# A change to a kernel

A Trainium2 kernel in Tile. Each change is traced through the code before it is run; then its result is given, and at the end why.

## The inputs

From the reference program:

~~~python
D_MODEL = 1024
BATCH = 1
SEQ = 512
DEPTH = 1
GRID_W = 64
CTX_LEN = 256
N_MIXERS = 2
EPS = 1e-6
GLA_HEADS = 4
GLA_KDIM = D_MODEL // 2
GLA_VDIM = D_MODEL
GLA_KHEAD = GLA_KDIM // GLA_HEADS
GLA_VHEAD = GLA_VDIM // GLA_HEADS
GLA_GATE_RANK = 16
GLA_GATE_NORM = 16.0
GLA_CHUNK = 64
POOL_WINDOWS = (2, 4, 8, 16)
POOL_GROUP = D_MODEL // len(POOL_WINDOWS)
N_EXPERTS = 16
N_EXPERT_GROUPS = 4
EXPERTS_PER_GROUP = N_EXPERTS // N_EXPERT_GROUPS
TOP_K = 2
D_EXPERT = D_MODEL // 2
kernel_name = 'hybrid_gla_pool_moe_prefix_dit'
_drawn_inputs = setup_inputs
def setup_inputs(seed: int = 0) -> dict:
    key = jax.random.key(seed)
    ks = jax.random.split(key, 24)
    n_gla = len(range(0, DEPTH, N_MIXERS))
    n_pool = len(range(1, DEPTH, N_MIXERS))
    f32 = jnp.float32
    def nrm(k, shape, fan):
        return jax.random.normal(k, shape, f32) * (fan ** -0.5)
    def rnd(k, shape, s):
        return jax.random.normal(k, shape, f32) * s
    return {
        'x': rnd(ks[0], (BATCH, SEQ, D_MODEL), 1.0),
        'c': rnd(ks[1], (BATCH, D_MODEL), 1.0),
        'ctx': rnd(ks[2], (BATCH, CTX_LEN, D_MODEL), 1.0),
        'c_ctx': rnd(ks[3], (D_MODEL,), 1.0),
        'norm1_g': 1.0 + rnd(ks[4], (DEPTH, D_MODEL), 0.02),
        'norm2_g': 1.0 + rnd(ks[5], (DEPTH, D_MODEL), 0.02),
        'w_mod': 0.5 * nrm(ks[6], (DEPTH, D_MODEL, 6 * D_MODEL), D_MODEL),
        'b_mod': rnd(ks[7], (DEPTH, 6 * D_MODEL), 0.02),
        'gla_w_in': nrm(ks[8], (n_gla, D_MODEL, 2 * GLA_KDIM + 2 * GLA_VDIM), D_MODEL),
        'gla_w_gate_a': nrm(ks[9], (n_gla, 2, D_MODEL, GLA_GATE_RANK), D_MODEL),
        'gla_w_gate_b': nrm(ks[10], (n_gla, 2, GLA_GATE_RANK, GLA_KDIM), GLA_GATE_RANK),
        'gla_b_gate': rnd(ks[11], (n_gla, 2, GLA_KDIM), 0.1),
        'gla_norm_g': 1.0 + rnd(ks[12], (n_gla, GLA_VHEAD), 0.02),
        'gla_w_out': nrm(ks[13], (n_gla, GLA_VDIM, D_MODEL), GLA_VDIM),
        'pool_w': nrm(ks[14], (n_pool, len(POOL_WINDOWS), POOL_GROUP, POOL_GROUP), POOL_GROUP),
        'pool_b': rnd(ks[15], (n_pool, len(POOL_WINDOWS), POOL_GROUP), 0.02),
        'pool_scale': 1.0 + rnd(ks[16], (n_pool, D_MODEL), 0.1),
        'w_router': nrm(ks[17], (D_MODEL, N_EXPERTS), D_MODEL),
        'b_router': rnd(ks[18], (N_EXPERTS,), 0.01),
        'w_gate_e': nrm(ks[19], (DEPTH, N_EXPERTS, D_MODEL, D_EXPERT), D_MODEL),
        'w_up_e': nrm(ks[20], (DEPTH, N_EXPERTS, D_MODEL, D_EXPERT), D_MODEL),
        'w_down_e': nrm(ks[21], (DEPTH, N_EXPERTS, D_EXPERT, D_MODEL), D_EXPERT),
        'final_g': 1.0 + rnd(ks[22], (D_MODEL,), 0.02),
    }
def setup_inputs(seed=0):
    import zlib
    import numpy as np
    out = dict(_drawn_inputs(seed))
    spreads = {}
    factors = {'c_ctx': 2.894,
     'norm1_g': 3.648,
     'gla_b_gate': 3.54,
     'gla_norm_g': 18.005,
     'final_g': 7.833,
     'norm2_g': 8.0,
     'b_router': 6.634}
    for name, (base, spread) in spreads.items():
        noise = np.random.default_rng([zlib.crc32(name.encode()), seed]).standard_normal(out[name].shape)
        drawn = base * np.exp(spread * noise) if base else spread * noise
        out[name] = jnp.asarray(drawn.astype(out[name].dtype))
    for name, factor in factors.items():
        out[name] = (out[name] * factor).astype(out[name].dtype)
    return out
~~~

## The kernel

This version passes the check below. Parts that the changes do not touch are left out, as marked.

~~~python
from contextlib import ExitStack
import concourse.bass as bass
import concourse.tile as tile
from concourse import mybir
from concourse._compat import with_exitstack
from concourse.masks import make_identity
F32 = mybir.dt.float32
F32R = mybir.dt.float32r
BF16 = mybir.dt.bfloat16
I32 = mybir.dt.int32
U8 = mybir.dt.uint8
AF = mybir.ActivationFunctionType
OP = mybir.AluOpType
AX = mybir.AxisListType
PSUM = bass.MemoryType.PSUM
P = 128
D = 1024
T = 512
TC = 256
NT = T // P
H = 4
EPS = 1e-6
GN = 1.0 / 16.0
QS = 128.0 ** -0.5
NE = 16
DE = 512
@with_exitstack
def dit_kernel(ctx: ExitStack, tc: tile.TileContext, I, out):
    nc = tc.nc
    V, S, G, PE = nc.vector, nc.scalar, nc.gpsimd, nc.tensor
    pool = lambda **k: ctx.enter_context(tc.tile_pool(**k))
# ... lines 32 to 38 left out
    def bank(p=None):
        p = p or pa
        return p.tile([P, 512], F32, tag="bk", name="bk")
    def mm3(o, ah, al, bh, bl, first, last):
        PE.matmul(o, ah, bh, start=first, stop=False)
        PE.matmul(o, ah, bl, start=False, stop=False)
        return PE.matmul(o, al, bh, start=False, stop=last)
    def split(hi, lo, full):
        S.copy(hi, full)
        return V.tensor_sub(lo, full, hi.bitcast(F32))
    S.preload_act_table_set("natural_log_exp_and_others")
    glctx = ExitStack()
    hctx = ExitStack()
    gl = glctx.enter_context(tc.tile_pool(name="gl", bufs=1))
    htc_pool = hctx.enter_context(tc.tile_pool(name="htc", bufs=1, side="right"))
    unit = lambda n, w=2048, dt=F32: gl.tile([P, w], dt, name=n)
    glt = lambda n, shape, dt=F32: gl.tile([P] + shape, dt, name=n)
    QQ, AA, A1 = unit("QQ", 4096), unit("AA", 4096), unit("A1")
    B = [unit("B0", 4096), cst.tile([P, 2048], F32, name="B1")]
    E0, F0 = unit("E0"), unit("F0")
    jk = gl.tile([P, 256], BF16, name="jk")
    KK = unit("KK", 4096)
    A = [KK[:, :2048], A1, QQ[:, :2048]]
# ... lines 62 to 65 left out
    raw = gl.tile([32, P], F32, name="raw")
# ... lines 67 to 69 left out
    ident = cst.tile([P, P], F32, name="ident")
# ... lines 71 to 78 left out
    wk = [stg.tile([P, 4, 512], F32, tag="st", name="st") for _ in range(2)]
    CH = [(0, 1), (1, 1), (2, 2), (4, 2), (6, 2)]
    wmA = []
    def load_mod(ch):
        k0, nk = CH[ch]
        wmA.append([wmb[ch][:, s * 1024:s * 1024 + 1024] if nk == 1 else wmb[(2 * ch - 2 + s) % 6] for s in range(2)])
        for s in range(2):
            wmA[ch][s] = wmA[ch][s].rearrange("p (k n) -> p k n", k=8)
            nc.sync.dma_start(wmA[ch][s], wm[:, :, s * 1024 + k0 * P:s * 1024 + (k0 + nk) * P])
        if ch != 1:
            k0 -= k0 % 2
            nc.sync.dma_start(wk[k0 // 4][:, k0 % 4:k0 % 4 + 2], win[:, k0:k0 + 2, 512:1024])
# ... lines 91 to 95 left out
    S.activation(sg, cc, AF.Exp, scale=-1.0)
# ... lines 97 to 103 left out
    def polish(y, v, t, n):
        for _ in range(n):
            V.tensor_mul(t, y, y)
            V.scalar_tensor_tensor(t, t, -0.5, v, op0=OP.mult, op1=OP.mult)
            V.scalar_tensor_tensor(y, t, 1.5, y, op0=OP.add, op1=OP.mult)
    epsc = cst.tile([P, 1], F32, name="epsc")
    V.memset(epsc, EPS)
    def rsqrt(y, ss, n, inv, tag, bias=EPS, act=True, between=None):
        v, t = (rs.tile([P, n], F32, tag=tag + x, name="rs" + x) for x in "vt")
        V.tensor_scalar(v, ss, inv, bias, op0=OP.mult, op1=OP.add)
        if act:
            l = rs.tile([P, n], F32, tag=tag + "l", name="rsl")
            S.activation(l, ss, AF.Ln, scale=inv, bias=epsc if bias is EPS else bias)
            S.activation(y, l, AF.Exp, scale=-0.5)
            if between:
                between()
            polish(y, v, t, 1)
        else:
            h = rs.tile([P, n], I32, tag=tag + "h", name="rsh")
# ... lines 123 to 128 left out
    fh, fl = (htl.tile([P, 6, T], F32R, name=n) for n in ("fh", "fl"))
    fx = htl.tile([P, 2, 2, T], F32R, name="fx")
    HK = (0, 1, 2, 3, 4, 6)
# ... lines 132 to 138 left out
    ng = cst.tile([P, 2], F32, name="ng")
    V.tensor_scalar(ng, vecs[:, 24:26], 0.5, None, op0=OP.mult)
    sh1, a1 = glt("sh1", [8, 2]), glt("a1", [8, 2])
    hhc, hlc = ([f[:, kt] for kt in range(8)] for f in (htc_pool.tile([P, 8, TC], F32R, name=n) for n in ("hhc", "hlc")))
# ... lines 143 to 146 left out
        for kt in range(8):
# ... lines 148 to 180 left out
    for ch, (k0, nk) in enumerate(CH):
        if ch:
            modulate(ch)
        for kt in range(k0, k0 + nk):
            for v, (hh, hl) in enumerate(((hhl, hll), (hhc, hlc))):
                f = xT[1 - v][:, kt]
                V.tensor_scalar(f, f, a1[:, kt, v:v + 1], sh1[:, kt, v:v + 1], op0=OP.mult, op1=OP.add)
                split(hh[kt], hl[kt], f)
    mrd = dram.tile([8, 512], F32, name="mrd")
    h2d = dram.tile([T, D], F32, name="h2d")
    accd = dram.tile([T + P, D], F32, name="accd")
# ... lines 192 to 195 left out
    def mod2(stage):
        h_, kt = divmod(m2[0], 8)
# ... lines 198 to 203 left out
        st = stage if stage is not None else stg.tile([P, 4, 512], F32, tag="st", name="st")
# ... lines 205 to 210 left out
    def mod2_row(h_):
        pm = bank()
        for c4 in range(4):
            PE.matmul(pm[32 * c4:32 * c4 + 32, :], ones32, m2[1 + h_][:, c4], start=True, stop=True, tile_position=(0, 32 * c4))
        V.tensor_add(mrow, mrow, pm)
        for c4 in range(4):
            G.dma_start(mrd[4 * h_ + c4:4 * h_ + c4 + 1, :], mrow[32 * c4:32 * c4 + 1, :])
    bg = []
    def adv(b):
        while b > 0 and bg:
            c = next(bg[0], None)
            if c is None:
                bg.pop(0)
            else:
                b -= c
    def load_w(src, k0):
        t = stg.tile([P, 4, 512], F32, tag="st", name="st")
        nc.sync.dma_start(t, src[:, k0:k0 + 4])
        return t
    cvs = [[cst.tile([P, 2, 512], F32R, name=n + str(k)) for n in ("wh", "wl")] for k in range(2)]
    cv2 = [gl.tile([P, 2, 512], F32R, name=n + "2") for n in ("wh", "wl")]
# ... lines 232 to 234 left out
    def conv(st):
        w = cvs.pop(0)
        cvs.append(w)
        if halves[0]:
            for k in range(2):
                S.copy(w[0][:, k], st[:, k])
                mark[0] = V.tensor_sub(w[1][:, k], st[:, k], w[0][:, k].bitcast(F32))
        else:
            mark[0] = split(w[0], w[1], st)
        return w
    def proj(col, lat_w, ctx_t, lat_t, sts=None, budget=0.0, mods=()):
        nl = 4 if (lat_w or lat_t) else 0
        ps = [bank() for _ in range(nl + (2 if ctx_t else 0))]
        for u in range(2):
            st = sts[u] if sts else load_w(win[:, :, col:col + 512], 4 * u)
            for k2 in range(2):
                wh, wl = conv(st[:, 2 * k2:2 * k2 + 2])
                for k in range(2):
                    kt = 4 * u + 2 * k2 + k
                    for n in range(nl):
                        if lat_w:
                            mm3(ps[n], wh[:, k, n * P:(n + 1) * P], wl[:, k, n * P:(n + 1) * P],
                                hhl[kt], hll[kt], kt == 0, kt == 7)
                        else:
                            mm3(ps[n], hhl[kt][:, n * P:(n + 1) * P], hll[kt][:, n * P:(n + 1) * P],
                                wh[:, k], wl[:, k], kt == 0, kt == 7)
                    for n in range(2 if ctx_t else 0):
                        mm3(ps[nl + n], hhc[kt][:, n * P:(n + 1) * P], hlc[kt][:, n * P:(n + 1) * P],
                            wh[:, k], wl[:, k], kt == 0, kt == 7)
                adv(budget)
# ... lines 265 to 270 left out
    KV, QV = (a.rearrange("p (h s t) -> p h s t", h=4, s=2) for a in (KK, QQ))
    KF, KB, QB, QF = KV[:, :, 0], KV[:, :, 1], QV[:, :, 0], QV[:, :, 1]
# ... lines 273 to 303 left out
    lz = [gl.tile([P, 768], F32R, name="lz0"), cv2[1].rearrange("p k n -> p (k n)")[:, 0:768]]
# ... lines 305 to 313 left out
    AV = AA.rearrange("p (z h t) -> p z h t", z=2, h=4)
    gtmp = E0.rearrange("p (s n) -> p s n", s=4)
    slot = [0]
    def gate(ps, dst, sh):
        tmp = gtmp[:, slot[0] % 4]
        slot[0] += 1
        if sh is not None:
            tmp = tmp.rearrange("p (a n) -> p a n", a=sh)
        S.activation(tmp, ps, AF.Abs)
        S.activation(tmp, tmp, AF.Exp, scale=-1.0)
        S.activation(tmp, tmp, AF.Ln, bias=1.0)
        V.scalar_tensor_tensor(dst, ps, 0.0, tmp, op0=OP.min, op1=OP.subtract)
# ... lines 326 to 343 left out
    def scans():
        for h in range(H):
            V.tensor_tensor_scan(GFc[:, h], smask, GFc[:, h], 0.0, op0=OP.mult, op1=OP.add)
            V.tensor_tensor_scan(GBc[:, h, 0:256], GBc[:, h, 0:256], smask, 0.0, op0=OP.add, op1=OP.mult)
            yield 0.7
# ... lines 349 to 356 left out
    def ctx_keys():
        V.tensor_scalar(tot16, GFc[:, :, 255], GN, None, op0=OP.mult)
        for h in range(H):
            S.activation(ec[:, 0, h], GFc[:, h], AF.Exp, scale=-GN, bias=tot16[:, h:h + 1])
        S.activation(ec[:, 1], GBc[:, :, 0:TC], AF.Exp, scale=GN)
        for z in range(2):
            for n in range(2):
                pt = bank(pb)
                for h in range(H):
                    PE.transpose(pt[:, h * P:(h + 1) * P], ec[:, z, h, n * P:(n + 1) * P], ident)
                V.tensor_mul(kcd[:, z, n], pt, kc[:, n])
                yield 0.6
# ... lines 369 to 380 left out
    def lvl_ps(Kt, Qt, off, w):
        ps = bank(pb)
        pv = ps[:, 0:8 * w].rearrange("p (a c i) -> p a c i", a=2, c=4)
        for a in range(2):
            for c in range(4):
                for q4 in range(4):
                    j0 = c * P + 32 * q4
                    i0 = c * P + (off(q4))
                    PE.matmul(pv[32 * q4:32 * q4 + 32, a, c], Kt(q4, a, j0), Qt(q4, a, i0),
                              start=True, stop=True, tile_position=(0, 32 * q4))
        return pv
    def both(v, h, t0, m):
        a = v[:, h, 0, t0:t0 + 32]
        return bass.AP(tensor=a.tensor, offset=a.offset, ap=[list(a.ap[0]), [2 * m, 16 // m], [512 + m, 2], [1, m]])
    EL = [E0, A1]
# ... lines 396 to 453 left out
    def row0():
        mod2_row(0)
        yield 0.5
# ... lines 457 to 469 left out
    srg = srp.tile([P, 4, 1024], F32, name="srg")
    half = lambda t, k: t[:, k * 1024:(k + 1) * 1024].rearrange("p (h e) -> p h e", h=4)
    SF = [half(A1, 0), half(AA, 0), half(AA, 2), half(F0, 0)]
    SB = [half(F0, 1), half(AA, 3), half(AA, 1), half(A1, 1)]
# ... lines 474 to 511 left out
    adv(1e9)
    tc.keep_in_program_order(S.preload_act_table_set("natural_log_exp_and_others"))
    wo = I["gla_w_out"][0].rearrange("(k p) n -> p k n", p=P)
    wou = [load_w(wo[:, :, 0:512], 4 * u) for u in range(2)]
    wou.append(B[1].rearrange("p (k n) -> p k n", k=4))
    nc.sync.dma_start(wou[2], wo[:, 0:4, 512:1024])
    for c in range(4):
        og = srg[:, c]
        ss = rs.tile([P, 4], F32, tag="oss", name="oss")
        rr = rs.tile([P, 4], F32, tag="orr", name="orr")
# ... lines 522 to 552 left out
    NO = 3
    su = [sm.tile([P, 2048], F32, name="su%d" % k) for k in range(9)]
    R = lambda n, shape, dt=F32: rt.tile([P] + shape, dt, name=n)
    NX, NY = 3, 2
    g1b = R("g1b", [D])
    xgb = [mo.tile([P, D], F32, tag="xg", name="xg", bufs=NX) for _ in range(NX)]
# ... lines 559 to 562 left out
    raw2 = rt.tile([24, P], F32, name="raw2")
# ... lines 564 to 569 left out
    n2b = mo.tile([P, D], F32, tag="t4", name="n2b", bufs=NY)
# ... lines 571 to 589 left out
    for kt in range(8):
# ... lines 591 to 595 left out
    PART = {"a": (0, 1), "b": (2, 3), "d": (4, 5)}
    wts = [{} for _ in range(NE)]
    def load_unit(u, e, s, hs=None):
        t = u[s] if s in u else free.pop(0)
        if t is None:
            t = stg.tile([P, 2048], F32, tag="st", name="st")
# ... lines 602 to 605 left out
        w = w[0, e] if isinstance(e, int) else w[0, bass.ds(e, 1)].rearrange("a k n -> (a k) n")
        h = range(kk) if hs is None else hs
        d = nc.sync.dma_start(t.rearrange("p (k n) -> p k n", k=kk)[:, h.start:h.stop],
                              w.rearrange("(k p) n -> p k n", p=P)[:, kk * v + h.start:kk * v + h.stop])
        if len(dmas) >= 3 and not isinstance(e, int):
            back = 2 if hs is not None or len(dmas) >= 88 else 3
            tc.add_manual_dep(d.ins, dmas[-back].ins.name, mybir.DependencyInfo(mybir.DependencyClass.Sync, mybir.DependencyReason.DATA), reason="queue depth")
        dmas.append(d)
        u[s] = t
    def load_part(u, e, part):
        for s in PART[part]:
            load_unit(u, e, s)
    def release(u, *us):
        free.extend(u.pop(s) for s in us)
        pump()
# ... lines 621 to 624 left out
    plg = pb.tile([P, 4, P], F32, tag="bk", name="plg")
    def oproj(ps, n, w, k, kt):
        mm3(ps, hhl[kt][:, n * P:(n + 1) * P], hll[kt][:, n * P:(n + 1) * P], w[0][:, k], w[1][:, k], kt == 0, kt == 7)
    def x1part(ps, n, hf, eng):
        sl = slice(hf * 512, hf * 512 + 512)
        xr = xrb[n]
        nc.sync.dma_start(xr, I["x"][0, n * P:(n + 1) * P, sl])
        V.tensor_mul(x1[:, n, sl], ps, g1b[:, sl])
        eng.tensor_add(x1[:, n, sl], x1[:, n, sl], xr)
        S.activation(mo.tile([P, 512], BF16, tag="ohx", name="jk2", bufs=NO), x1[:, n, sl], AF.Square, accum_out=ss2[:, n, hf:hf + 1])
    def turn(n, hf, eng=None):
        pt = bank().rearrange("p (k t) -> p k t", k=4)
        for k in range(4):
            kt = 4 * hf + k
            PE.transpose(pt[:, k], x1[:, n, kt * P:(kt + 1) * P], ident)
        x1T[n] = mo.tile([P, DE], F32, tag="he", name="he", bufs=3).rearrange("p (k t) -> p k t", k=4)
        (V.tensor_copy if eng is V else S.copy)(x1T[n], pt)
    def logits(n, hf):
        for k in range(4):
            o, own = (plg3[32 * k:32 * k + 32], True) if n == 3 else (plg[32 * k:32 * k + 32, n], False)
            PE.matmul(o, wra[:, 4 * hf + k], x1T[n][:, k], start=own and hf == 0, stop=n > 1 and hf == 1, tile_position=(0, 32 * k))
# ... lines 646 to 649 left out
    wou.append(load_w(wo[:, :, 512:1024], 4))
    load_part(wts[0], 0, "a")
    load_part(wts[0], 0, "b")
    for k2 in range(4):
        w = first[k2] if k2 < 2 else wconv(2 * k2)
        if k2 == 3:
            with tc.issue_after(mark[0].ins):
                V.scalar_tensor_tensor(a2b, a2b, 1.0, n2b, op0=OP.add, op1=OP.mult)
        for k in range(2):
            for n in range(4):
                oproj(ps[n], n, w, k, 2 * k2 + k)
    load_part(wts[1], 1, "a")
    for n in range(4):
        x1part(ps[n], n, 0, G)
    ps = [bank() for _ in range(4)]
    V.tensor_scalar(ss2[:, :, 2:3], ss2[:, :, 0:1], 1.0 / D, EPS, op0=OP.mult, op1=OP.add)
    w = [wconv(8), wconv(10)]
    load_part(wts[0], 0, "d")
    cvs.append([fx[:, 0], fx[:, 1]])
    ea = [wts[0][x].rearrange("p (k n) -> p k n", k=4)[:, 2 * k2:2 * k2 + 2] for k2 in range(2) for x in PART["a"]]
    for g in range(4):
        for n in range(4):
# ... lines 672 to 680 left out
    NS = 2
    ND = NE - NS
    CAPS = [128] * NS + [192, 160, 128, 128, 112, 88, 80, 64, 64, 64, 64, 64, 32, 32]
# ... lines 684 to 726 left out
    NTL = len(tiles)
# ... lines 728 to 731 left out
    def ln_exp(n):
        V.tensor_scalar(rsv[:, n:n + 1], ss2[:, n, 1:2], 1.0 / D, ss2[:, n, 2:3], op0=OP.mult, op1=OP.add)
        S.activation(rstd2[:, n:n + 1], ss2[:, n, 1:2], AF.Ln, scale=1.0 / D, bias=ss2[:, n, 2:3])
        S.activation(rstd2[:, n:n + 1], rstd2[:, n:n + 1], AF.Exp, scale=-0.5)
    def refine(n):
        y, v, t = rstd2[:, n:n + 1], rsv[:, n:n + 1], lss
        V.tensor_scalar(t, y, y, v, op0=OP.mult, op1=OP.mult)
        V.tensor_scalar(t, t, -0.5, 1.5, op0=OP.mult, op1=OP.add)
        V.tensor_mul(y, y, t)
    def scaled(n, eng, *hs):
        if h2[n] is None:
            h2[n] = mo.tile([P, D], F32, tag="t4", name="h2", bufs=NY) if n < 3 else xgb[0]
        for h in hs:
            sl = slice(h * 512, h * 512 + 512)
            eng.tensor_mul(h2[n][:, sl], x1[:, n, sl], a2b[:, sl])
    def normed(n):
        V.scalar_tensor_tensor(h2[n], h2[n], rstd2[:, n:n + 1], sh2b, op0=OP.mult, op1=OP.add)
        nc.sync.dma_start(h2d[n * P:(n + 1) * P, :], h2[n])
    def second(n):
        x1part(ps[n], n, 1, V)
        nc.sync.dma_start(accd[n * P:(n + 1) * P, :], x1[:, n])
    def project(n, *ks):
        for kt in ks or range(4, 8):
            oproj(ps[n], n, w[kt // 2], kt % 2, kt)
    def score(n):
        PE.matmul(pf[n // 3][:, n], lgT[:, n * P:(n + 1) * P], sel16, start=True, stop=True)
    def add_bias(n):
        V.scalar_tensor_tensor(lg[:, n], pf[n // 3][:, n], rstd2[:, n:n + 1], lb, op0=OP.mult, op1=OP.add)
# ... lines 760 to 791 left out
    lgT = mo.tile([P, DE], F32, tag="he", name="he", bufs=3)
# ... lines 793 to 809 left out
    def warm(n):
        pw = bank(pb)
        for k in range(n):
            PE.matmul(pw, hhl[0][:, 0:P], hhl[0], start=k == 0, stop=k == n - 1)
# ... lines 814 to 836 left out
    V.tensor_reduce(gm, gr, axis=AX.X, op=OP.max)
    V.tensor_tensor(gr, gr, gm.unsqueeze(2).to_broadcast([P, 4, 4]), op=OP.is_equal)
    grb = gr.rearrange("p t g -> p (t g)").unsqueeze(2).to_broadcast([P, 16, 4])
    ohs = R("ohs", [4, NE], BF16)
    V.scalar_tensor_tensor(ohs.rearrange("p t (g e) -> p (t g) e", g=4), rk16, 1.5, grb, op0=OP.is_lt, op1=OP.mult)
    pp = bank(pb)[:, 0:5 * NE].rearrange("p (t e) -> p t e", t=5)
    PE.matmul(pp[:, 0:4], tri, ohs, start=True, stop=False)
    for t in range(3):
        PE.matmul(pp[:, t + 1:4], ones, ohs[:, t].unsqueeze(1).to_broadcast([P, 3 - t, NE]), start=False, stop=t == 2)
    for t in range(4):
        PE.matmul(pp[:, 4], ones, ohs[:, t], start=t == 0, stop=t == 3)
    zm = R("zm", [4, NE])
    cnt = R("cnt", [NE])
    V.scalar_tensor_tensor(zm, pp[:, 0:4], 1.0, ohs, op0=OP.add, op1=OP.mult)
    warm(2)
    hot = mo.tile([P, DE], F32, tag="he", name="hot", bufs=3).rearrange("p (t s) -> p t s", t=4)
    big1 = mo.tile([P, D], F32, tag="t4", name="big1", bufs=NY)
    for t in range(4):
        hotl = V.tensor_scalar(hot[:, t], iot[:, 0:P], zm[:, t, 0:1], rstd2[:, t:t + 1], op0=OP.is_equal, op1=OP.mult)
    def collect(k4):
        pt = bank().rearrange("p (k t) -> p k t", k=4)
        full = mo.tile([P, DE], F32, tag="he", name="full", bufs=3).rearrange("p (k t) -> p k t", k=4)
        for k in range(4):
            kt = 4 * k4 + k
            for t in range(4):
                m = PE.matmul(pt[:, k], x1[:, t, kt * P:(kt + 1) * P], hot[:, t], start=t == 0, stop=t == 3)
        for k in range(4):
            kt = 4 * k4 + k
            S.activation(full[:, k], pt[:, k], AF.Identity, scale=m2T[:, 8 + kt:9 + kt], bias=m2T[:, kt:kt + 1])
        return full, m
    collected = [collect(k4) for k4 in range(2)]
    ctx2.close()
    load_part(wts[1], 1, "b")
    load_part(wts[1], 1, "d")
    V.tensor_copy(cnt, pp[:, 4])
    gix, gix2, gsl = R("gix", [NTL], I32), R("gix2", [NTL], I32), R("gsl", [NTL])
    pis, ixf = R("pis", [NTL, 7]), R("ixf", [NTL])
    def index_of(c0, tiles, pos, vals, wide=False, two=False):
        n = len(tiles)
        cs = slice(c0, c0 + n)
        pi = bank()[:, 0:9 * n].rearrange("p (e v) -> p e v", v=9)
        pj = bank()[:, 0:9 * n].rearrange("p (e v) -> p e v", v=9) if two else pi
        hs = []
        for j, (e, o, w) in enumerate(tiles):
            h = mo.tile([P, 4, P], BF16, tag="ohx", name="ohx", bufs=NO)
            hs.append(h)
            it = iot[:, o:o + P] if w > 64 else (iot2 if w > 32 else iot4)[:, o // P]
            if two or wide:
                V.tensor_tensor(h, it.unsqueeze(1).to_broadcast([P, 4, P]), pos(e).unsqueeze(2).to_broadcast([P, 4, P]), op=OP.is_equal)
            else:
                for t in range(4):
                    V.tensor_scalar(h[:, t], it, pos(e)[:, t:t + 1], None, op0=OP.is_equal)
            m = 2 if two else 9
            for t in range(4):
                PE.matmul(pi[:, j, 0:m], h[:, t], vals(e)[:, t, 0:m], start=t == 0, stop=t == 3)
        x = ixf[:, cs]
        V.scalar_tensor_tensor(x, pi[:, :, 1], pid[:, 1:2], pid[:, 0:1].to_broadcast([P, n]), op0=OP.mult, op1=OP.add)
        def gates_of():
            q = pis[:, cs]
            V.tensor_copy(q, pj[:, :, 2:9])
            g = lambda s: q[:, :, s]
            for s in (0, 3):
                V.tensor_add(g(s), g(s), g(s + 1))
                V.tensor_add(g(s), g(s), g(s + 2))
            V.tensor_sub(g(3), g(3), g(0))
            V.tensor_mul(g(3), g(3), g(6))
            return V.tensor_add(gsl[:, cs], g(3), g(0))
        def second_part():
            for j, (e, _, _) in enumerate(tiles):
                for t in range(4):
                    PE.matmul(pj[:, j, 2:9], hs[j][:, t], vals(e)[:, t, 2:9], start=t == 0, stop=t == 3)
            return gates_of()
        if two:
            return V.tensor_add(gix[:, cs], pi[:, :, 0], x), second_part
        V.tensor_add(x, pi[:, :, 0], x)
        V.tensor_copy(gix[:, cs], x)
        quad = [int(w <= 32) for _, _, w in tiles]
        j0 = 0
        for j in range(1, n + 1):
            if j == n or quad[j] != quad[j0]:
                a = quad[j0]
                V.tensor_scalar(gix2[:, c0 + j0:c0 + j], ixf[:, c0 + j0:c0 + j], 2.0 + 2 * a, top[:, a:a + 1], op0=OP.mult, op1=OP.add)
                j0 = j
        return gates_of()
    vals = lambda e: rv[:, :, e]
    with tc.issue_after(collected[1][1].ins):
        last, rest = index_of(0, tiles[0:NS], lambda e: zm[:, :, e], vals, two=True)
    ctx2 = ExitStack()
    ctx2.enter_context(tc.issue_after(hotl.ins))
    cd = cnt[:, NS:NE]
    b3 = lambda a: a[:, 0:ND * ND].rearrange("p (a b) -> p a b", a=ND)
    rke, eidf, eid = R("rke", [NE]), R("eidf", [ND]), R("eid", [ND], I32)
    V.memset(rke[:, 0:NS], 0.0)
    f_, e_ = cd.unsqueeze(1).to_broadcast([P, ND, ND]), cd.unsqueeze(2).to_broadcast([P, ND, ND])
    V.tensor_tensor(b3(big2), f_, e_, op=OP.is_equal)
    V.tensor_tensor(b3(big1), f_, e_, op=OP.is_gt)
    V.tensor_mul(b3(big2), b3(big2), tlt[:, NS:NE, NS:NE])
    V.tensor_add(b3(big1), b3(big1), b3(big2))
    V.tensor_reduce(rke[:, NS:NE], b3(big1), axis=AX.X, op=OP.add)
    perm = R("perm", [ND, ND])
    V.tensor_tensor(perm, iof[:, 0:ND].unsqueeze(2).to_broadcast([P, ND, ND]),
                    rke[:, NS:NE].unsqueeze(1).to_broadcast([P, ND, ND]), op=OP.is_equal)
    V.tensor_mul(b3(big2), perm, iof[:, NS:NE].unsqueeze(1).to_broadcast([P, ND, ND]))
    V.tensor_reduce(eidf, b3(big2), axis=AX.X, op=OP.add)
    last = eidl = V.tensor_copy(eid, eidf)
    ctx2.close()
    for n in (2, 3):
        with tc.issue_after(eidl.ins):
            scaled(n, V, 0, 1)
            normed(n)
    zk, zp = R("zk", [4, ND]), R("zp", [4, ND])
    with tc.issue_after(last.ins):
        oh = R("oh", [2, 4, NE])
        for k in range(2):
            V.scalar_tensor_tensor(oh[:, k].rearrange("p t (g e) -> p (t g) e", g=4), rk16, float(k), grb, op0=OP.is_equal, op1=OP.mult)
    with tc.issue_after(last.ins):
        last = V.scalar_tensor_tensor(zk, oh[:, 1, :, NS:NE], 1024.0, zm[:, :, NS:NE], op0=OP.mult, op1=OP.add)
    def ranked():
        zz = big1[:, 0:4 * ND * ND].rearrange("p (t a b) -> p t a b", t=4, a=ND)
        V.tensor_mul(zz, zk.unsqueeze(2).to_broadcast([P, 4, ND, ND]), perm.unsqueeze(1).to_broadcast([P, 4, ND, ND]))
        V.tensor_reduce(zk, zz, axis=AX.X, op=OP.add)
        V.tensor_scalar(rv[:, :, NS:NE, 8], zk, 1000.0, None, op0=OP.is_gt)
        V.scalar_tensor_tensor(zp, rv[:, :, NS:NE, 8], -1024.0, zk, op0=OP.mult, op1=OP.add)
    def weights():
        wsel, wsum, gate = big2[:, 256:384].rearrange("p (k t e) -> p k t e", k=2, t=4), R("wsum", [4]), R("gate", [2, 4])
        G.tensor_mul(wsel, oh, sc.unsqueeze(1).to_broadcast([P, 2, 4, NE]))
        for n in (8, 4, 2, 1):
            G.tensor_add(wsel[:, :, :, 0:n], wsel[:, :, :, 0:n], wsel[:, :, :, n:2 * n])
        wk = wsel[:, :, :, 0]
        G.tensor_add(wsum, wk[:, 0], wk[:, 1])
        with tc.issue_after(last.ins):
            V.reciprocal(wsum, wsum)
        G.tensor_mul(gate, wk, wsum.unsqueeze(1).to_broadcast([P, 2, 4]))
        gsp = R("gsp", [2, 3, 4], BF16)
        for s in range(3):
            G.tensor_copy(gsp[:, :, s], gate)
            if s < 2:
                G.tensor_sub(gate, gate, gsp[:, :, s])
        S.copy(rv[:, :, :, 2:8], gsp.rearrange("p k s t -> p t (k s)").unsqueeze(2).to_broadcast([P, 4, NE, 6]))
        S.copy(rv[:, :, 0:NS, 8], oh[:, 1, :, 0:NS])
    halves[0] = False
    g2b = g1b
    nc.scalar.dma_start(g2b, rowb(3))
    fh, fl = (f.rearrange("p k t -> p (k t)") for f in (fh, fl))
    slots = [1, 0, 1]
    parts = lambda d, A: d.rearrange("r (a n) -> (r a) n", a=A)
    def gather(xg, src, idx, n):
        G.indirect_dma_start(out=xg, out_offset=None, in_=src, in_offset=bass.IndirectOffsetOnAxis(ap=idx, axis=0),
                             bounds_check=n - 1, oob_is_err=False)
    def scatter_add(dst, idx, y, n, err=True):
        G.indirect_dma_start(out=dst, out_offset=bass.IndirectOffsetOnAxis(ap=idx, axis=0), in_=y, in_offset=None,
                             bounds_check=n - 1, oob_is_err=err, compute_op=OP.add)
    def xbuf():
        slots[2] += 1
        return xgb[(slots[2] - 1) % NX]
    def areas():
        k = slots[0]
        slots[0] += 1
        return [f[:, (k % 2) * 1024:(k % 2) * 1024 + 1024] for f in (fh, fl)]
    def heareas():
        k = slots[1]
        slots[1] += 1
        return [f[:, 2048 + (k % 2) * 512:2560 + (k % 2) * 512] for f in (fh, fl)]
    class Tile_:
        def __init__(s, c, w):
            s.w = w
            s.idx, s.gs = gix[0:w, c:c + 1], gsl[0:w, c:c + 1]
            s.xg = xbuf()[0:w]
            gather(s.xg, h2d[:, :], s.idx, T)
        def xT(s):
            s.xh, s.xl = [f.rearrange("p (k t) -> p k t", k=8)[:, :, 0:s.w] for f in areas()]
            for k4 in range(2):
                pt = bank().rearrange("p (k t) -> p k t", k=4)
                for k in range(4):
                    kt = 4 * k4 + k
                    PE.transpose(pt[:, k, 0:s.w], s.xg[:, kt * P:(kt + 1) * P], ident[0:s.w, 0:s.w])
                sl = slice(4 * k4, 4 * k4 + 4)
                s.mark0 = split(s.xh[:, sl], s.xl[:, sl], pt[:, :, 0:s.w])
            s.pg, s.pu = bank()[0:s.w], bank()[0:s.w]
        def gu(s, kt, k, gw, uw):
            for o, (wh, wl) in ((s.pg, gw), (s.pu, uw)):
                s.last = mm3(o, s.xh[:, kt], s.xl[:, kt], wh[:, k], wl[:, k], kt == 0, kt == 7)
        def act(s):
            s.he = mo.tile([P, DE], F32, tag="he", name="he", bufs=3)[0:s.w]
            S.activation(s.he, s.pg, AF.Silu)
            V.tensor_mul(s.he, s.he, s.pu)
        def tr(s):
            s.hh, s.hl = [f.rearrange("p (k t) -> p k t", k=4)[:, :, 0:s.w] for f in heareas()]
            pt = bank(pb).rearrange("p (k t) -> p k t", k=4)[:, :, 0:s.w]
            for k in range(4):
                PE.transpose(pt[:, k], s.he[:, k * P:(k + 1) * P], ident[0:s.w, 0:s.w])
            split(s.hh, s.hl, pt)
            s.py = [bank()[0:s.w], bank()[0:s.w]]
        def dn(s, kt, w):
            for a in range(2):
                mm3(s.py[a], s.hh[:, kt], s.hl[:, kt], w[0][:, a], w[1][:, a], kt == 0, kt == 3)
        def store(s):
            s.y = y = mo.tile([P, D], F32, tag="t4", name="y", bufs=NY)[0:s.w]
            for a in range(2):
                sl = slice(a * 512, a * 512 + 512)
                s.mark = V.scalar_tensor_tensor(y[:, sl], s.py[a], s.gs, g2b[0:s.w, sl], op0=OP.mult, op1=OP.mult)
        def scatter(s):
            scatter_add(accd[:, :], s.idx, s.y, T + P)
    class First(Tile_):
        def __init__(s, c, w):
            s.w = w
            s.idx, s.gs = gix[0:w, c:c + 1], gsl[0:w, c:c + 1]
        def xT(s):
            s.pg, s.pu = bank(), bank()
        def gu(s, kt, k, gw, uw):
            for o, w in ((s.pg, gw), (s.pu, uw)):
                PE.matmul(o, collected[kt // 4][0][:, kt % 4], w[:, k], start=kt == 0, stop=kt == 7)
    class Part:
        def __init__(s, c, w):
            s.idx, s.gs, s.late, s.mark = gix2[:, c:c + 1], gsl[:, c:c + 1], None, None
            s.w, s.A = w, P // w
            s.n, s.nk = D // s.A, 8 // s.A
            s.xg = xbuf()
            gather(s.xg[:, 0:s.n], parts(h2d, s.A), s.idx, s.A * T)
        def xT(s):
            pt = bank()
            for k in range(s.nk):
                PE.transpose(pt[:, k * P:(k + 1) * P], s.xg[:, k * P:(k + 1) * P], ident)
            xr = s.xg[:, 512:512 + s.n]
            V.tensor_copy(xr, pt[:, 0:s.n])
            s.xr = xr.rearrange("p (k a t) -> p k a t", k=s.nk, a=s.A)
            s.p = bank()[:, 0:s.n]
        def groups(s, o, l, r, first, last):
            for a in range(s.A):
                PE.matmul(o[s.w * a:s.w * a + s.w], l, r(a), start=first, stop=last, tile_position=(0, s.w * a))
        def gu(s, kt, k, gw, uw):
            c = lambda a: a * s.n % 512
            s.groups(s.p, s.xr[:, kt % s.nk, kt // s.nk], lambda a: (gw, uw)[2 * a // s.A][:, k, c(a):c(a) + s.n], kt == 0, kt == 7)
        def act(s):
            s.he = mo.tile([P, DE], F32, tag="he", name="he", bufs=3)
            S.copy(s.he[:, 0:s.n], s.p)
        def tr(s):
            pt = bank(pb)
            for k in range(s.nk):
                PE.transpose(pt[:, k * P:(k + 1) * P], s.he[:, k * P:(k + 1) * P], ident)
            pt = pt[:, 0:s.n].rearrange("p (k a t) -> p k a t", k=s.nk, a=s.A)
            s.hr = s.he[:, 0:s.n // 2].rearrange("p (k a t) -> p k a t", k=s.nk, a=s.A // 2)
            S.activation(s.hr, pt[:, :, 0:s.A // 2], AF.Silu)
            V.tensor_mul(s.hr, s.hr, pt[:, :, s.A // 2:s.A])
            s.py = bank()[:, 0:s.n]
        def dn(s, kt, w):
            s.groups(s.py, s.hr[:, kt % s.nk, kt // s.nk], lambda a: w[:, a * s.n:a * s.n + s.n], kt == 0, kt == 3)
        def store(s):
            if s.late is not None:
                V.scalar_tensor_tensor(s.late, s.py, s.gs, fin["g2"][:, 0:s.n], op0=OP.mult, op1=OP.mult)
                s.y = s.late
                return
            s.y = y = mo.tile([P, D], F32, tag="t4", name="y", bufs=NY)[:, 0:s.n]
            for a in range(s.A):
                q = slice(s.w * a, s.w * a + s.w)
                s.mark = V.scalar_tensor_tensor(y[q], s.py[q], s.gs[q], g2b[q, a * s.n:a * s.n + s.n], op0=OP.mult, op1=OP.mult)
        def scatter(s):
            scatter_add(parts(accd, s.A), s.idx, s.y, s.A * (T + P), False)
    class Expert:
        def __init__(s, tls, first=False):
            s.raw, s.turned = all(w <= 64 for _, w in tls), False
            s.tls = [(First if first else Tile_ if w > 64 else Part)(c, w) for c, w in tls]
        def up(s, u, part):
            if part == "a":
                for t in s.tls:
                    t.xT()
            g_, u_ = [u[x].rearrange("p (k n) -> p k n", k=4) for x in PART[part]]
            raw = s.raw or isinstance(s.tls[0], First)
            for k2 in range(2):
                if not raw:
                    with ExitStack() as cc:
                        if s is ex[1] and part == "a":
                            for i in [scored[0], eidl]:
                                cc.enter_context(tc.issue_after(i.ins))
                        gw, uw = [conv(f[:, 2 * k2:2 * k2 + 2]) for f in (g_, u_)]
                for k in range(2):
                    for t in s.tls:
                        w = (2 * k2 + k, g_, u_) if raw or isinstance(t, Part) else (k, gw, uw)
                        t.gu(4 * (part == "b") + 2 * k2 + k, *w)
            if part == "b":
                for t in s.tls:
                    t.act()
            release(u, *PART[part])
        def turn(s):
            if not s.turned:
                for t in s.tls:
                    t.tr()
            s.turned = True
        def down(s, u):
            s.turn()
            for kt in range(4):
                w = u[4 + kt // 2][:, kt % 2 * D:kt % 2 * D + D]
                if not s.raw:
                    ws = conv(w.rearrange("p (a n) -> p a n", a=2))
                for t in s.tls:
                    t.dn(kt, w if isinstance(t, Part) else ws)
                if kt % 2:
                    release(u, 4 + kt // 2)
            for t in s.tls:
                t.store()
            s.mark = s.tls[-1].mark
        def scatter(s):
            for t in s.tls:
                t.scatter()
    queue = []
    for i in range(2, NE):
        for j, part in [(i, "a"), (i, "b")] if i in (2, NE - 1) else [(i, "a"), (i - 1, "d"), (i, "b")] + [(i, "d")] * (i == NE - 2):
            queue += [(j, s) for s in PART[part]]
    regs = {}
    def pump():
        while queue and free:
            i, s = queue.pop(0)
            if i not in regs:
                p_ = order[i] - NS
                regs[i] = nc.values_load(eid[0:1, p_:p_ + 1], engines=[nc.sync.engine], min_val=0, max_val=NE - 1)
            load_unit(wts[i], regs[i], s)
    def index_for(g):
        c0 = cols[order[g[0]]][0][0]
        c1 = cols[order[g[-1]]][-1][0] + 1
        index_of(c0, tiles[c0:c1], lambda e: zp[:, :, e - NS], vals, wide=g[0] == 2)
    one = raw2[0:1, :]
    ss3, rstd3 = R("ss3", [4]), R("rstd3", [4])
    fin = {}
    def finish_consts():
        f, e = free.pop(0), free.pop(0)
        fin["g"], fin["j"], fin["row"] = f[:, 0:1024], f[:, 1024:2048], f[0:1, 1024:2048]
        fin["y"], fin["z"] = [[u[:, h * 1024:h * 1024 + 1024] for u in (free.pop(0), free.pop(0)) for h in range(2)] for _ in range(2)]
        fin["h"], fin["g2"], fin["y15"] = [e[:, k * 512:k * 512 + 512] for k in range(3)]
        nc.scalar.dma_start(fin["row"], I["final_g"].rearrange("(o n) -> o n", o=1))
        V.memset(one, 1.0)
        lay("g2", g2b)
    def lay(name, src):
        A = P // tiles[-1][2]
        for a in range(A):
            q, n = slice(P // A * a, P // A * (a + 1)), D // A
            S.copy(fin[name][q, 0:n], src[q, a * n:a * n + n])
    def finish_g():
        for a in range(2):
            sl = slice(a * 512, a * 512 + 512)
            pt = bank()
            PE.matmul(pt, one, fin["row"][:, sl], start=True, stop=True)
            S.copy(fin["g"][:, sl], pt)
        lay("h", fin["g"])
    def finish_load(ts=range(4)):
        for t in ts:
            nc.sync.dma_start(fin["y"][t], accd[t * P:(t + 1) * P, :])
    def squares(t):
        S.activation(fin["j"], fin["y"][t], AF.Square, accum_out=ss3[:, t:t + 1])
    def finish_rsqrt(t):
        rsqrt(rstd3[:, t:t + 2], ss3[:, t:t + 2], 2, 1.0 / D, "a", between=(lambda: finish_mul(3)) if t else None)
    def finish_mul(t):
        (V if t % 2 else G).tensor_mul(fin["z"][t], fin["y"][t], fin["g"])
    def finish(t):
        z, r = fin["z"][t], rstd3[:, t:t + 1]
        V.tensor_scalar(z, z, r, None, op0=OP.mult)
        nc.sync.dma_start(out[0, t * P:(t + 1) * P, :], z)
    def finish_half(t):
        squares(t)
        finish_mul(t)
        if t == 0:
            finish_mul(1)
        squares(t + 1)
        finish_rsqrt(t)
        finish(t)
        finish(t + 1)
    QA = P // tiles[-1][2]
    SELP = wr.rearrange("p k e -> p (k e)")
    sv = SELP.rearrange("p (a b) -> p a b", a=QA)
    for a in range(QA):
        ia = ident[:, a * P // QA:(a + 1) * P // QA].unsqueeze(1).to_broadcast([P, QA, P // QA])
        V.tensor_add(sv, sv, ia) if a else V.tensor_copy(sv, ia)
    lrs = R("lrs", [1])
    def late_rows(t):
        t.z = xbuf()[:, 0:t.n]
        gather(t.z, parts(accd, t.A), t.idx, t.A * T)
    def late_add(t):
        V.tensor_add(t.z, t.z, t.y)
    def late_square(t):
        S.activation(mo.tile([P, 512], BF16, tag="ohx", name="jk3", bufs=NO)[:, 0:t.n], t.z, AF.Square, accum_out=lss)
    def late_out(t):
        pt = bank(pb)
        PE.matmul(pt[:, 0:1], SELP, lss, start=True, stop=True)
        rsqrt(lrs, pt[:, 0:1], 1, 1.0 / D, "x")
        V.scalar_tensor_tensor(t.z, t.z, lrs, fin["h"][:, 0:t.n], op0=OP.mult, op1=OP.mult)
    def late_store(t):
        G.indirect_dma_start(out=parts(out[0], t.A), out_offset=bass.IndirectOffsetOnAxis(ap=t.idx, axis=0), in_=t.z, in_offset=None,
                             bounds_check=t.A * T - 1, oob_is_err=False)
    with tc.manual_schedule(engines={G.engine}):
        ex = [Expert(cols[order[0]], True)]
        ex.append(Expert(cols[order[1]]))
        weights()
        ranked()
        for i in range(NE - 1):
            ex[i].up(wts[i], "a")
            if i == 1:
                with tc.issue_after(ex[1].tls[0].last.ins):
                    rest()
                    index_for(range(2, 4))
            while i and len(ex) < min(NE, i + 3):
                ex.append(Expert(cols[order[len(ex)]]))
            if i:
                ex[i - 1].down(wts[i - 1])
            ex[i].up(wts[i], "b")
            if i % 2 and i + 3 < NE:
                index_for(range(i + 3, min(i + 5, NE)))
            if i:
                ex[i - 1].scatter()
    finish_consts()
    tail = {G.engine, V.engine, S.engine, PE.engine, nc.sync.engine}
    with tc.manual_schedule(engines=tail):
        p_, q_ = ex[NE - 2:]
        p, q = p_.tls[0], q_.tls[0]
        p.late = mo.tile([P, D], F32, tag="t4", name="y", bufs=NY)[:, 0:p.n]
        q.late = fin["y15"][:, 0:q.n]
        p_.down(wts[NE - 2])
        p_.scatter()
        G.drain()
        finish_g()
        q_.up(wts[NE - 1], "a")
        q_.up(wts[NE - 1], "b")
        for c in "uFab":
            if c == "F":
                finish_load()
            elif c in "0123":
                finish_load([int(c)])
            else:
                load_unit(wts[NE - 1], regs[NE - 1], {"u": 4}.get(c, 5), {"a": range(1), "b": range(1, 2)}.get(c))
        late_rows(q)
        q_.turn()
        S.preload_act_table_set("natural_log_exp_and_others")
        for h in range(2):
            finish_half(2 * h)
        q_.down(wts[NE - 1])
        late_add(q)
        late_square(q)
        late_out(q)
        late_store(q)
    ctx2 = ExitStack()
    ctx2.enter_context(tc.issue_after(ex[10].mark.ins))
    NB = 9
    cap = R("cap", [NE])
    tmp4 = rk16
    step = tmp4.rearrange("p a b -> p (a b)")[:, 0:NE]
    V.memset(cap, float(CAPS[-1]))
    for r in range(ND - 1):
        if CAPS[NS + r] > CAPS[NS + r + 1]:
            V.tensor_scalar(step, rke, r + 0.5, float(CAPS[NS + r] - CAPS[NS + r + 1]), op0=OP.is_lt, op1=OP.mult)
            V.tensor_add(cap, cap, step)
    V.memset(cap[:, 0:NS], 128.0)
    cand, capb = lg, R("capb", [4, NE])
    for b in range(4):
        V.tensor_scalar(capb[:, b], cap, 128.0 * b, None, op0=OP.add)
        V.tensor_tensor(cand[:, b], cnt, capb[:, b], op=OP.is_gt)
    cf = cand.rearrange("p b e -> p (b e)")
    cr = sel.rearrange("p t e -> p (t e)")
    V.tensor_tensor_scan(cr, cf, cf, 0.0, op0=OP.add, op1=OP.bypass)
    nblk = R("nblk", [1], I32)
    V.tensor_scalar(nblk, cr[:, 63:64], float(NB), None, op0=OP.min)
    V.tensor_mul(cr, cr, cf)
    eidb, eidi, off = R("eidb", [NB]), R("eidi", [NB], I32), R("off", [NB])
    ohe = big2[:, 256:256 + NB * NE].rearrange("p (k e) -> p k e", k=NB)
    pmo, k1o = [f.rearrange("p (x t) -> p x t", x=NB) for f in (sc.rearrange("p t e -> p (t e)")[:, 0:4 * NB], big2[:, 512 - 4 * NB:512])]
    t64 = big2[:, 0:64]
    for x in range(NB):
        V.scalar_tensor_tensor(t64, cr, float(x + 1), capb.rearrange("p b e -> p (b e)"), op0=OP.is_equal, op1=OP.mult)
        V.tensor_reduce(off[:, x:x + 1], t64, axis=AX.X, op=OP.add)
        V.tensor_scalar(t64, cr, float(x + 1), None, op0=OP.is_equal)
        V.tensor_reduce(ohe[:, x], t64.rearrange("p (b e) -> p e b", b=4), axis=AX.X, op=OP.add)
        ob = ohe[:, x].unsqueeze(1).to_broadcast([P, 4, NE])
        V.tensor_mul(tmp4.rearrange("p (t e) f -> p t (e f)", t=4), zm, ob)
        V.tensor_reduce(pmo[:, x], tmp4.rearrange("p (t e) f -> p t (e f)", t=4), axis=AX.X, op=OP.add)
        V.tensor_mul(tmp4.rearrange("p (t e) f -> p t (e f)", t=4), oh[:, 1], ob)
        V.tensor_reduce(k1o[:, x], tmp4.rearrange("p (t e) f -> p t (e f)", t=4), axis=AX.X, op=OP.add)
    V.tensor_mul(big2[:, 0:NB * NE].rearrange("p (x e) -> p x e", x=NB), ohe, iof.unsqueeze(1).to_broadcast([P, NB, NE]))
    V.tensor_reduce(eidb, big2[:, 0:NB * NE].rearrange("p (x e) -> p x e", x=NB), axis=AX.X, op=OP.add)
    V.tensor_copy(eidi, eidb)
    V.tensor_sub(pmo, pmo, off.unsqueeze(2).to_broadcast([P, NB, 4]))
    pmx = R("pmx", [4])
    ctx2.close()
    n = nc.values_load(nblk[0:1, 0:1], min_val=0, max_val=NB)
    with tc.For_i(0, n, 1) as x:
        e = nc.values_load(eidi[0:1, bass.ds(x, 1)], engines=[nc.sync.engine], min_val=0, max_val=NE - 1)
        V.tensor_copy(pmx, pmo[:, bass.ds(x, 1), :].rearrange("p a t -> p (a t)"))
        V.tensor_copy(rv[:, :, 0, 8], k1o[:, bass.ds(x, 1), :].rearrange("p a t -> p (a t)"))
        index_of(0, [(0, 0, P)], lambda e_: pmx, lambda e_: rv[:, :, 0])
        q.scatter()
        V.tensor_scalar(gix2[:, NTL - 1:NTL], gix2[:, NTL - 1:NTL], 2 * q.A * T, None, op0=OP.add)
        o, u = Expert([(0, P)]), {}
        keep = list(free)
        for part in "abd":
            load_part(u, e, part)
        o.up(u, "a")
        o.up(u, "b")
        o.down(u)
        o.scatter()
        finish_load()
        finish_half(0)
        finish_half(2)
        free[:] = keep
_INS = ["x", "c", "ctx", "c_ctx", "norm1_g", "norm2_g", "w_mod", "b_mod", "gla_w_in", "gla_w_gate_a",
        "gla_w_gate_b", "gla_b_gate", "gla_norm_g", "gla_w_out", "w_router", "b_router", "w_gate_e",
        "w_up_e", "w_down_e", "final_g"]
def kernel(**inputs):
    import numpy as _np
    import concourse.bacc as _bacc
    from concourse.bass_utils import run_bass_kernel_spmd as _run
    nc = _bacc.Bacc("TRN2", target_bir_lowering=False, num_devices=1)
    arrays, ins = {}, {}
    for name in _INS:
        a = _np.ascontiguousarray(inputs[name])
        arrays[f"in_{name}_dram"] = a
        ins[name] = nc.dram_tensor(f"in_{name}_dram", a.shape, mybir.dt.from_np(a.dtype), kind="ExternalInput").ap()
    out = nc.dram_tensor("out_0_dram", (1, T, D), F32, kind="ExternalOutput").ap()
    with tile.TileContext(nc) as tc:
        dit_kernel(tc, ins, out)
    r = _run(nc, [arrays], core_ids=[0])
    return r.results[0]["out_0_dram"]
~~~

## The check

Each version is built for the chip and then run in the instruction-level simulator with its race detector on. The run must end, and the outputs must be finite and agree with the reference within bounds. A version can fail by a data race, a semaphore race, a deadlock, NaN or inf, wrong values, a read of memory that it has not written, or a refusal by the build. The simulator fills memory that was never written with NaN and refuses most reads of bytes that still belong to an earlier tile. Tile gives a tile its slot at its first write; tiles of one tag take their slots in the order in which the code first writes them, while other ready work may be reordered; a deadlock over slots is found when the kernel is built.

## Change 1, to the kernel above

~~~diff
--- before.py
+++ after.py
@@ -1227,6 +1227,8 @@
         weights()
         ranked()
         for i in range(NE - 1):
+            if i == 1:
+                ex[0].down(wts[0])
             ex[i].up(wts[i], "a")
             if i == 1:
                 with tc.issue_after(ex[1].tls[0].last.ins):
@@ -1234,7 +1236,7 @@
                     index_for(range(2, 4))
             while i and len(ex) < min(NE, i + 3):
                 ex.append(Expert(cols[order[len(ex)]]))
-            if i:
+            if i > 1:
                 ex[i - 1].down(wts[i - 1])
             ex[i].up(wts[i], "b")
             if i % 2 and i + 3 < NE:
~~~

### Trace

1. The diff, hunk by hunk.
   - Hunk 1 adds `if i == 1: ex[0].down(wts[0])` ahead of `ex[1].up(wts[1], "a")`. It touches the `fh`/`fl` he areas, one `pb` bank for `tr`, two banks for `py`, `cvs`, units 4 and 5 of `wts[0]`, `free`/`queue`, a `t4` tile `y`, `g2b` and `gsl`.
   - Hunk 2 turns `if i:` into `if i > 1:`, so the down at the old place starts with `ex[1]` at i=2.

2. Count of downs. Before: i=1 gives `ex[0]`, i=2 gives `ex[1]`, i=14 (the hand-off after 13) never occurs at 15 because `range(NE - 1)` ends at 14, which gives `ex[13]`; `ex[14]` is in the tail. After: i=1 gives `ex[0]` from the new line, i=2 to 14 give `ex[1]` to `ex[13]`. Each expert goes down exactly once, and none is dropped or doubled.

3. What the move passes over. At i=1 the old sequence is `ex[1].up "a"`, `rest()`, `index_for(range(2, 4))`, construction of `ex[2]` and `ex[3]`, `ex[0].down`, `ex[1].up "b"`. The new sequence puts `ex[0].down` in front of all of these. So each value that down reads needs a writer earlier than `ex[1].up "a"`.

4. Weights and activations. Is `wts[0]` "d" there? `load_part(wts[0], 0, "d")` is traced well before. `s.he` is written in `act` at the end of `ex[0].up(..., "b")`, at i=0. `tr` reads `s.he` and writes `s.hh`, `s.hl` from `heareas()`, slot counter 0. `g2b` is filled by `nc.scalar.dma_start(g2b, rowb(3))` before the class definitions. These are all in place.

5. Unit release. Is the queue upset? At i=0 the up releases units 0 to 3 of `wts[0]`; now units 4 and 5 follow before units 0 and 1 of `wts[1]`. `pump` pops whichever unit is free, and `regs` reads `eid`, already written by `eidl`. The body of `load_unit` is partly left out, but only the choice of buffer changes. The order of release shows no fault.

6. Banks. `rest` holds `pj`, created by `bank()` inside `index_of(0, tiles[0:NS], ..., two=True)`, but its slot comes at its first write, in `second_part`. Down's `py` pair and `pt` are now written before that. `py` is read by `store`, right afterwards, so no wait on a later bank appears in the printed lines.

7. Now `store`. `First` inherits `Tile_.store`: `V.scalar_tensor_tensor(y[:, sl], s.py[a], s.gs, g2b[0:s.w, sl], ...)`. `First.__init__` sets `s.gs = gsl[0:w, c:c + 1]`; for the first expert this is a column inside 0 to NS-1, that is, 0 or 1. Who writes `gsl` there, and when?

8. Writers of `gsl`: the only printed one is `return V.tensor_add(gsl[:, cs], g(3), g(0))` in `gates_of`. With `two=True`, `index_of` returns early, at `return V.tensor_add(gix[:, cs], pi[:, :, 0], x), second_part`, so `gates_of` has not run for columns 0 to 1. It runs through `rest()`, whose call stands in the loop at i=1 after `ex[1].up(wts[1], "a")`. `index_for` covers experts 2 and up and writes other columns, also later. `gsl` is created as `R("gsl", [NTL])`, with no memset or copy.

9. Could the scheduler put `rest()` first? Tile takes its dependencies from the order in which accesses are traced. Formerly `store` came after `rest()` and had a read-after-write edge on `gsl`. Now the read is traced first, so `rest()` is a later write that must wait for the read. Besides, `rest()` sits under `tc.issue_after(ex[1].tls[0].last.ins)`, and adds that PE edge to its matmuls. No schedule that keeps these edges gives `store` the gates.

10. What the read meets. `gsl` has had no write at all, so the tile has no slot from a first write, and its bytes are unwritten or hold remains of an earlier tile. The pointer scalar `s.gs` is read in both halves, a=0 and a=1. If the read went through, the value would pass into `y` and by `ex[0].scatter()` into `accd`; the refusal of the read precedes that.

11. Remaining places. `ex[0].scatter()` still follows `ex[1].up "b"` and uses `s.idx` from `gix`, written in the first half of `index_of`. `ex[1].down` at i=2 reads its `gsl` column after `rest()`. `conv` pops and appends `cvs` in program order, tracked as usual.

12. Weighing. Only the `gsl` read is faulty, and it is certain on every schedule: the gate column of `ex[0]` is read before its sole writer. NaN in the output is the second form this could take, a refusal at build the third. The forecast is a read of memory never written.

Verdict before the run: it reads memory that it has not written, or goes out of bounds (chance of passing: 3 in 100).

### Result

The version read memory that it had not written, or went out of bounds.

~~~text
RuntimeError: Attempt to read data for sbuf tensor gsl_3328 (id: 177) accessed memory that's potentially conflicting with
  - QQ_82 (line 54, id: 6)
~~~

## Trying a fix

Steps 7 to 10 found this fault. The tensor being read is `gsl_3328`, the source of `s.gs`; `QQ_82` (line 54, id 6) is the earlier tile whose bytes it met. A repair must run `rest()` before the moved down; both values it selects were prepared by `weights()`.

~~~diff
--- before.py
+++ after.py
@@ -1229,9 +1229,9 @@
         for i in range(NE - 1):
             if i == 1:
+                rest()
                 ex[0].down(wts[0])
             ex[i].up(wts[i], "a")
             if i == 1:
                 with tc.issue_after(ex[1].tls[0].last.ins):
-                    rest()
                     index_for(range(2, 4))
             while i and len(ex) < min(NE, i + 3):
~~~

`rest()` now writes columns 0 and 1 of `gsl` before `store` reads either, and its `rv` operands come from `weights()`, already traced. It must leave the `issue_after` block, since `ex[1].tls[0].last` does not exist yet. Its bank is read and finished before the `py` pair, so fewer banks overlap. `big1` has had its last use in `ranked()`, which frees a `t4` slot for `y`. The remaining risk is the changed order of buffers in `free`, whose set-up is partly left out. Chance of passing: 86 in 100.

The patched version passed the check.

The run confirms that `gsl` is written in time once `rest()` precedes the down; it was not run on a chip. The patch cures the fault and gives up the place of `rest()` behind `ex[1].up(wts[1], "a")` with its `issue_after`. "A repair must run `rest()` before the moved down" is too strong: only `t.store()` at its end reads `gsl`. "Both values" is loose for `rv` columns 2 to 8. That fewer banks overlap was not tested.

## Why change 1 failed

For most reads, a tile is readable only after a traced write to the same column, and Tile builds its edges from that traced order. With `two=True`, `index_of` hands back `second_part` uncalled, so the gate columns are written when `rest()` is called, not when `index_of` is. In the kernel before the change, `rest()` stood ahead of `ex[0].down` in the i=1 trip.

The code settles the chip side: the gate factor would be leftover bytes, multiplied into `y` and added to `accd`, so results there would be wrong too (not run).

The trace in hindsight. Steps 7 to 9 decided it, and they hold. Two statements of detail are loose. Step 2: "i=14 (the hand-off after 13) never occurs at 15" is muddled; i does reach 14, and that trip gives `ex[13]`, as the same step then says. Step 12 ranks "NaN in the output" as a second form; the message shows an earlier tile's bytes refused at the read, so no NaN fill was met. Steps 8 and 12 leave out that `index_of(0, [(0, 0, P)], ...)` in the closing `For_i` also writes column 0 of `gsl` through `gates_of`; it comes later still, so the verdict stands. Step 5 rested on the partly left-out `load_unit`, and says so; the patched version, which keeps the new order of release, passed. The result settles step 10's doubt between unwritten bytes and an earlier tile's remains: it was the latter.

To carry over. When a block is moved ahead of a deferred call such as `rest()`, list every operand the block reads through its last helper, including pointer scalars, and find where each is first written in the new order.
